# Two-layer transformer block with mixed attention, spatial gating, pooling and convolutional feed-forward

A Trainium2 kernel in Tile, and a series of changes to it. Each change is traced through the code, then its result is given.

The kernel streams the projection and feed-forward weight blocks from HBM into `raw` tiles, and `split_one` turns each into a high part `h` (Scalar) and a remainder `lo` (Vector), both float32r. TensorE multiplies these with split activations, such as `xTh` and `xTl`, in three matmuls per product, accumulating in PSUM banks handed out by `psum()`. Each of the two layers runs a mixer (token projections, two kinds of causal attention, gating and pooling) and a gated feed-forward with a short convolution, each followed by `layer_norm` on the two row halves. Rows 128 to 255 are normalised late, through a returned closure, so that the next stage can start on rows 0 to 127. Tracked data dependencies and the slot counts of the tile tags order the engines, and `weights` requests splits a fixed number of units ahead of use.

## The inputs

The reference program's inputs, by name, type and shape:

~~~text
x: float32 [1, 256, 1024]
w_in: float32 [2, 1024, 2308]
b_forget: float32 [2, 4]
sgu_ln_g: float32 [2, 256]
sgu_ln_b: float32 [2, 256]
sgu_w: float32 [2, 4, 128, 128]
sgu_b: float32 [2, 4, 128]
pool_w: float32 [2, 4, 64, 64]
pool_scale: float32 [2, 256]
w_o: float32 [2, 1024, 1024]
ln1_g: float32 [2, 1024]
ln1_b: float32 [2, 1024]
w_up: float32 [2, 1024, 5632]
conv_w: float32 [2, 3, 5632]
conv_b: float32 [2, 5632]
w_down: float32 [2, 2816, 1024]
ln2_g: float32 [2, 1024]
ln2_b: float32 [2, 1024]
~~~

## The kernel

This version passes the check below.

~~~python
import math
from contextlib import ExitStack
import concourse.bass as bass
import concourse.tile as tile
from concourse import mybir
from concourse._compat import with_exitstack
F32 = mybir.dt.float32
F32R = mybir.dt.float32r
AF = mybir.ActivationFunctionType
ALU = mybir.AluOpType
AX = mybir.AxisListType
P = 128
S = 256
DM = 1024
DEPTH = 2
NKT = DM // P
DFF = 2816
NPAIR = DFF // P
HD = 64
ALPHA = (2 * DEPTH) ** 0.25
LN_EPS = 1e-5
MASK = -(2.0**100)
RAWS = 5
UNITS = 9
AHEAD = 4
NTOK = 3
NSKEW_DN = 6
WU = 1040
W2 = 7
YB = 8
O_ORDER = (4, 5, 2, 3, 6, 7, 0, 1)
DOWN_AFTER = {j: (j - 1,) for j in range(6, NPAIR)}
DOWN_AFTER.update({3: (0,), 4: (1, 2), 5: (3, 4), NPAIR: (NPAIR - 1,)})
CW_COS, CW_SIN, CW_ID, CW_TRI, CW_MASK, CW_INV = 0, 512, 1024, 1152, 1408, 1536
CW = 2048
@with_exitstack
def hybrid_block(ctx, tc, x, xT, wA1, wA2, wA3, wZ, wO, wU, wD, lnp, vecs, sguwT, colp, convp, poolw, consts, out):
    nc = tc.nc
    ctx.enter_context(nc.allow_low_precision("float32r parts of an exact split"))
    cpool = ctx.enter_context(tc.tile_pool(name="cpool", bufs=1))
    wpool = ctx.enter_context(tc.tile_pool(name="wpool", bufs=2))
    apool = ctx.enter_context(tc.tile_pool(name="apool", bufs=2))
    ppool = ctx.enter_context(tc.tile_pool(name="ppool", bufs=8, space=bass.MemoryType.PSUM))
    def psum():
        return ppool.tile([P, 512], F32, tag="ps", name="ps")
    cst = cpool.tile([P, CW], F32, name="cst")
    cos2 = cst[:, CW_COS:CW_COS + 512]
    sin2 = cst[:, CW_SIN:CW_SIN + 512]
    ident = cst[:, CW_ID:CW_ID + P]
    tri = cst[:, CW_TRI:CW_TRI + 256]
    inv = cst[:, CW_INV:CW_INV + 512].rearrange("p (g t) -> p g t", g=2)
    ident_r = cpool.tile([P, P], F32R, name="ident_r")
    mask_r = cpool.tile([P, P], F32R, name="mask_r")
    tri_r = cpool.tile([P, 256], F32R, name="tri_r")
    neghalf = cpool.tile([P, 4], F32, name="neghalf")
    stream = []
    index = {}
    def plan(key, src, width):
        index[key] = len(stream)
        stream.append((src, width))
    for l in range(DEPTH):
        for i in range(4):
            plan((l, "A1", i), wA1[l, i], 1024)
        for i in range(2):
            plan((l, "A2", i), wA2[l, i], 1040)
        for i in range(2):
            plan((l, "A3", i), wA3[l, i], 1024)
        for i in range(10):
            plan((l, "Z", i), wZ[l, i], 1024)
        for i, kt in enumerate(O_ORDER):
            plan((l, "O", kt), wO[l, kt], 1024)
        for j in range(NPAIR + 4):
            if j < NPAIR:
                for c in range(2):
                    plan((l, "U", j, c), wU[l, j, c], 1024)
            for kt in DOWN_AFTER.get(j, ()):
                plan((l, "D", kt), wD[l, kt], 1024)
    units = {}
    loaded = {}
    done = {"dma": 0, "split": 0}
    def load_one(pieces=1):
        i = done["dma"]
        src, width = stream[i]
        raw = wpool.tile([P, WU], F32, tag="raw", name="raw", bufs=RAWS)
        n = width // pieces
        for p in range(pieces):
            nc.sync.dma_start(raw[:, p * n:(p + 1) * n], src[:, p * n:(p + 1) * n])
        loaded[i] = raw
        done["dma"] += 1
    def split_one(pieces=1):
        i = done["split"]
        width = stream[i][1]
        while done["dma"] <= i:
            load_one(pieces)
        raw = loaded.pop(i)
        h = wpool.tile([P, WU], F32R, tag="wh", name="wh", bufs=UNITS)
        lo = wpool.tile([P, WU], F32R, tag="wl", name="wl", bufs=UNITS)
        n = width // pieces
        for p in range(pieces):
            ps = slice(p * n, (p + 1) * n)
            nc.scalar.copy(h[:, ps], raw[:, ps])
            nc.vector.tensor_sub(lo[:, ps], raw[:, ps], h[:, ps].bitcast(F32))
        units[i] = (h, lo)
        done["split"] += 1
        while done["dma"] < min(done["split"] + RAWS, len(stream)):
            load_one()
    def weights(key, ahead=AHEAD):
        i = index[key]
        while done["split"] <= min(i + ahead, len(stream) - 1):
            split_one()
        return units[i]
    xTh = cpool.tile([P, NKT, S], F32R, name="xTh")
    xTl = cpool.tile([P, NKT, S], F32R, name="xTl")
    x_sb = [None, None]
    def load_x():
        for m in range(2):
            x_sb[m] = apool.tile([P, DM], F32, tag=f"x{m}", name=f"x{m}", bufs=1)
            nc.sync.dma_start(x_sb[m], x[m * P:(m + 1) * P, :])
    for g, kn in enumerate((1, 1, 2, 4)):
        k0 = (0, 1, 2, 4)[g]
        ks = slice(k0, k0 + kn)
        xt = wpool.tile([P, WU], F32, tag="raw", name="xt", bufs=RAWS)
        xv = xt[:, :kn * S].rearrange("p (k t) -> p k t", k=kn)
        nc.sync.dma_start(xv, xT[:, ks, :])
        if g == 0:
            load_one(2)
        nc.scalar.copy(xTh[:, ks, :], xv)
        nc.vector.tensor_sub(xTl[:, ks, :], xv, xTh[:, ks, :].bitcast(F32))
        if g == 1:
            split_one(2)
        elif g > 1:
            split_one()
    nc.gpsimd.memset(neghalf, -0.5)
    nc.sync.dma_start(cst, consts)
    weights((0, "A1", 3), 0)
    nc.vector.tensor_copy(ident_r, ident)
    nc.vector.tensor_copy(mask_r, cst[:, CW_MASK:CW_MASK + P])
    nc.vector.tensor_copy(tri_r, tri)
    def bcast_rows(src, n):
        return bass.AP(tensor=src.tensor, offset=src.offset, ap=[[0, P], [1, n]])
    lay = {}
    def load_layer(l):
        d = {}
        d["vec"] = apool.tile([P, 516], F32, tag="vec", name="vec", bufs=1)
        nc.sync.dma_start(d["vec"], bcast_rows(vecs[l], 516))
        d["col"] = apool.tile([P, 6], F32, tag="col", name="col")
        nc.sync.dma_start(d["col"], colp[l])
        d["sw"] = apool.tile([P, 4, P], F32, tag="sw", name="sw", bufs=1)
        nc.sync.dma_start(d["sw"], sguwT[l])
        nc.gpsimd.affine_select(out=d["sw"], in_=d["sw"], pattern=[[0, 4], [1, P]], compare_op=ALU.is_ge,
                                fill=0.0, base=0, channel_multiplier=-1)
        d["pw"] = apool.tile([P, 2, P], F32, tag="pw", name="pw", bufs=1)
        nc.sync.dma_start(d["pw"], poolw[l])
        lay[l] = d
    def load_conv(l):
        cv = apool.tile([P, 4, 2 * NPAIR], F32, tag="conv", name="conv", bufs=1)
        nc.sync.dma_start(cv, convp[l])
        lay[l]["conv"] = cv
    def load_ln(l, which):
        t = apool.tile([P, 2, DM], F32, tag="lnp", name="lnp", bufs=1)
        row = lnp[l, which]
        nc.sync.dma_start(t, bass.AP(tensor=row.tensor, offset=row.offset, ap=[[0, P], [DM, 2], [1, DM]]))
        return t
    def layer_norm(m, acc, ln, final):
        r = apool.tile([P, DM], F32, tag="r", name="r", bufs=1)
        st = apool.tile([P, 2, 6], F32, tag="lnst", name="lnst")
        for n in range(2):
            ns = slice(512 * n, 512 * n + 512)
            nc.vector.scalar_tensor_tensor(r[:, ns], x_sb[m][:, ns], ALPHA, acc[n], op0=ALU.mult, op1=ALU.add)
            nc.vector.bn_stats(st[:, n, :], r[:, ns])
        mv = apool.tile([P, 4], F32, tag="mv", name="mv")
        nc.vector.bn_aggr(mv[:, 0:2], st.rearrange("p a b -> p (a b)"))
        nc.gpsimd.tensor_scalar(mv[:, 2:3], mv[:, 1:2], LN_EPS, None, op0=ALU.add)
        nc.gpsimd.tensor_tensor(mv[:, 3:4], mv[:, 2:3], neghalf[:, 0:1], op=ALU.pow)
        xn = apool.tile([P, DM], F32, tag=f"x{m}", name=f"x{m}", bufs=1)
        for n in range(2):
            ns = slice(512 * n, 512 * n + 512)
            nc.vector.scalar_tensor_tensor(r[:, ns], r[:, ns], mv[:, 0:1], ln[:, 0, ns],
                                           op0=ALU.subtract, op1=ALU.mult)
        for n in range(2):
            ns = slice(512 * n, 512 * n + 512)
            nc.vector.scalar_tensor_tensor(xn[:, ns], r[:, ns], mv[:, 3:4], ln[:, 1, ns],
                                           op0=ALU.mult, op1=ALU.add)
            if final:
                nc.sync.dma_start(out[m * P:(m + 1) * P, ns], xn[:, ns])
        x_sb[m] = xn
        def turn(n):
            tp = psum()
            for k in range(4):
                nc.tensor.transpose(tp[:, k * P:(k + 1) * P], xn[:, 512 * n + k * P:512 * n + (k + 1) * P], ident)
            tv = tp.rearrange("p (k t) -> p k t", k=4)
            ks, ms = slice(4 * n, 4 * n + 4), slice(m * P, (m + 1) * P)
            nc.scalar.copy(xTh[:, ks, ms], tv)
            nc.vector.tensor_sub(xTl[:, ks, ms], tv, xTh[:, ks, ms].bitcast(F32))
        return turn
    def y_transposed(ysb, yh, yl):
        tp = psum()
        for m in range(2):
            nc.tensor.transpose(tp[:, m * P:(m + 1) * P], ysb[:, m, :], ident)
        nc.scalar.copy(yh, tp[:, :S])
        nc.vector.tensor_sub(yl, tp[:, :S], yh.bitcast(F32))
    def mixer(l, norm2):
        d = lay[l]
        vec = d["vec"]
        yT = {}
        for kt in range(NKT):
            yh = apool.tile([P, S], F32R, tag="yh", name="yh", bufs=YB)
            yl = apool.tile([P, S], F32R, tag="yl", name="yl", bufs=YB)
            yT[kt] = (yh, yl)
        V, U, VN = [], [], []
        zf = apool.tile([P, 2, 4], F32, tag="zf", name="zf")
        tok = {}
        def tokens(key, m):
            wd, nk = {"A1": (512, 2), "A2": (260, 4), "A3": (256, 4)}[key]
            ms = slice(m * P, (m + 1) * P)
            acc = psum()
            for k in range(NKT):
                h, lo = weights((l, key, k // nk))
                o = (k % nk) * wd
                wh, wl = h[:, o:o + wd], lo[:, o:o + wd]
                a = acc[:, :wd]
                nc.tensor.matmul(a, xTh[:, k, ms], wh, start=(k == 0), stop=False)
                nc.tensor.matmul(a, xTh[:, k, ms], wl, start=False, stop=False)
                nc.tensor.matmul(a, xTl[:, k, ms], wh, start=False, stop=(k == NKT - 1))
            if key == "A1":
                v = apool.tile([P, 512], F32, tag=f"v{m}", name="v", bufs=1)
                nc.scalar.copy(v, acc)
                V.append(v)
            elif key == "A2":
                u = apool.tile([P, S], F32, tag="u", name="u")
                nc.scalar.activation(u, acc[:, :256], AF.Gelu)
                nc.vector.tensor_add(zf[:, m, :], acc[:, 256:260], vec[:, 512:516])
                U.append(u)
            else:
                gv = apool.tile([P, 4, HD], F32, tag="gv", name="gv")
                nc.scalar.activation(gv.rearrange("p g c -> p (g c)"), acc[:, :256], AF.Gelu)
                st = apool.tile([P, 4, 6], F32, tag="sst", name="sst")
                mv = apool.tile([P, 4, 2], F32, tag="smv", name="smv")
                rs = apool.tile([P, 2, 4], F32, tag="srs", name="srs")
                for g in range(4):
                    nc.vector.bn_stats(st[:, g, :], gv[:, g, :])
                for g in range(4):
                    nc.vector.bn_aggr(mv[:, g, :], st[:, g, :])
                nc.gpsimd.tensor_scalar(rs[:, 0, :], mv[:, :, 1], LN_EPS, None, op0=ALU.add)
                nc.gpsimd.tensor_tensor(rs[:, 1, :], rs[:, 0, :], neghalf, op=ALU.pow)
                for g in range(4):
                    nc.vector.tensor_scalar(gv[:, g, :], gv[:, g, :], mv[:, g, 0:1], rs[:, 1, g:g + 1],
                                            op0=ALU.subtract, op1=ALU.mult)
                gf = gv.rearrange("p g c -> p (g c)")
                nc.gpsimd.tensor_mul(gf, gf, vec[:, 0:256])
                nc.gpsimd.tensor_add(gf, gf, vec[:, 256:512])
                VN.append(gv)
        order = (("A1", 0), ("A1", 1), ("A2", 0), ("A2", 1), ("A3", 0), ("A3", 1))
        if norm2 is not None:
            order = (("A1", 0), ("A2", 0), ("A1", 1), ("A2", 1), ("A3", 0), ("A3", 1))
        for i, (key, m) in enumerate(order):
            tokens(key, m)
            if i == 0 and norm2 is not None:
                turn1 = norm2()
            if i == 1 and norm2 is not None:
                turn1(0)
                turn1(1)
        if norm2 is None:
            load_x()
        zz = zf.rearrange("p m h -> p (m h)")
        nz = apool.tile([P, 8], F32, tag="nz", name="nz")
        w = apool.tile([P, 8], F32, tag="w", name="w")
        t1 = apool.tile([P, 8], F32, tag="t1", name="t1")
        s1 = apool.tile([P, 8], F32, tag="s1", name="s1")
        s2 = apool.tile([P, 8], F32, tag="s2", name="s2")
        pl = apool.tile([P, 8], F32, tag="pl", name="pl")
        nlog = apool.tile([P, 2, 4], F32, tag="nlog", name="nlog")
        nlf = nlog.rearrange("p m h -> p (m h)")
        nh = apool.tile([P, 2, 4], F32R, tag="nh", name="nh")
        nl = apool.tile([P, 2, 4], F32R, tag="nl", name="nl")
        cq = apool.tile([P, 2, 4], F32, tag="cq", name="cq")
        def forget_gates():
            nc.vector.scalar_tensor_tensor(nz, zz, -1.0, zz, op0=ALU.mult, op1=ALU.min)
            nc.scalar.activation(w, nz, AF.Exp)
            nc.vector.tensor_scalar(t1, w, 2.0, None, op0=ALU.add)
            nc.vector.reciprocal(t1, t1)
            nc.vector.tensor_mul(s1, w, t1)
            nc.vector.tensor_mul(s2, s1, s1)
            nc.vector.tensor_scalar(pl, s2, 1.0 / 15, None, op0=ALU.mult)
            for c in (13, 11, 9, 7, 5, 3):
                nc.vector.scalar_tensor_tensor(pl, pl, 1.0 / c, s2, op0=ALU.add, op1=ALU.mult)
            nc.vector.scalar_tensor_tensor(pl, pl, 1.0, s1, op0=ALU.add, op1=ALU.mult)
            nc.vector.tensor_scalar(t1, zz, 0.0, None, op0=ALU.min)
            nc.vector.scalar_tensor_tensor(nlf, pl, 2.0, t1, op0=ALU.mult, op1=ALU.subtract)
            nc.vector.tensor_copy(nh, nlog)
            nc.vector.tensor_sub(nl, nlog, nh.bitcast(F32))
        def cumulate():
            cps = psum()
            nc.tensor.matmul(cps[:, 0:4], tri[:, 0:P], nlog[:, 0, :], start=True, stop=True)
            nc.tensor.matmul(cps[:, 4:8], tri[:, P:2 * P], nlog[:, 0, :], start=True, stop=False)
            nc.tensor.matmul(cps[:, 4:8], tri[:, 0:P], nlog[:, 1, :], start=False, stop=True)
            nc.vector.tensor_scalar(cq.rearrange("p m h -> p (m h)"), cps[:, 0:8], -1.0, None, op0=ALU.mult)
        yc = [apool.tile([P, 2, P], F32, tag="yc", name="yc") for _ in range(2)]
        def gating():
            for m in range(2):
                ps = psum()
                for g in range(4):
                    gs = slice(g * HD, (g + 1) * HD)
                    nc.tensor.matmul(ps[:, gs], d["sw"][:, g, :], VN[m][:, g, :], start=True, stop=True)
                for g in range(4):
                    gs = slice(g * HD, (g + 1) * HD)
                    nc.vector.scalar_tensor_tensor(yc[g // 2][:, m, (g % 2) * HD:(g % 2 + 1) * HD], ps[:, gs],
                                                   d["col"][:, g:g + 1], U[m][:, gs], op0=ALU.add, op1=ALU.mult)
        def gating_out():
            for kt in range(2):
                y_transposed(yc[kt], *yT[4 + kt])
        zacc = {}
        def feature(i, c):
            if c == 0:
                zacc[i] = psum()
            h, lo = weights((l, "Z", 2 * i + c))
            a = zacc[i][:, c * S:(c + 1) * S]
            for k in range(NKT):
                wh, wl = h[:, k * P:(k + 1) * P], lo[:, k * P:(k + 1) * P]
                nc.tensor.matmul(a, wh, xTh[:, k, :], start=(k == 0), stop=False)
                nc.tensor.matmul(a, wh, xTl[:, k, :], start=False, stop=False)
                nc.tensor.matmul(a, wl, xTh[:, k, :], start=False, stop=(k == NKT - 1))
        att = {}
        def rotary(i, z_i):
            acc = zacc[z_i]
            z = apool.tile([P, 512], F32, tag="w2", name="zrot", bufs=W2)
            nc.scalar.copy(z, acc)
            sw = apool.tile([P, 512], F32, tag="w2", name="swp", bufs=W2)
            nc.vector.stream_shuffle(sw, z, [(q + 8) % 16 if q < 16 else q for q in range(32)])
            nc.gpsimd.tensor_mul(sw, sw, sin2)
            qk = apool.tile([P, 2, S], F32, tag="w2", name="qk", bufs=W2)
            qf = qk.rearrange("p a t -> p (a t)")
            nc.vector.tensor_mul(qf, acc, cos2)
            nc.vector.tensor_add(qf, qf, sw)
            att[0, i] = {"qk": qk}
        def forget(i, z_i):
            acc = zacc[z_i]
            qk = apool.tile([P, 2, S], F32, tag="w2", name="qk", bufs=W2)
            nc.scalar.mul(qk[:, 0, :], acc[:, :S], HD ** -0.5)
            nc.scalar.copy(qk[:, 1, :], acc[:, S:])
            att[1, i] = {"qk": qk}
        def scores(mx, i):
            t = att[mx, i]
            qk = t["qk"]
            nm = apool.tile([P, 2, 2], F32, tag="nm", name="nm")
            sm = t["sm"] = apool.tile([P, 2, 2], F32, tag="sm", name="sm")
            sc = []
            for hh in range(2):
                rows = slice(hh * HD, (hh + 1) * HD)
                ps = psum()
                sc.append(ps)
                for m in range(2):
                    o, n = (0, P) if m == 0 else (P, 2 * P)
                    a, dg = ps[:, o:o + n], ps[:, o + n - P:o + n]
                    nc.tensor.matmul(a, qk[rows, 0, m * P:(m + 1) * P], qk[rows, 1, 0:n], start=True, stop=False)
                    if mx == 1:
                        for part in (nh, nl):
                            hd = 2 * i + hh
                            nc.tensor.matmul(a, part[:, 0, hd:hd + 1].to_broadcast([P, P]), tri_r[:, 0:n],
                                             start=False, stop=False)
                            if m == 1:
                                nc.tensor.matmul(dg, part[:, 1, hd:hd + 1].to_broadcast([P, P]), tri_r[:, 0:P],
                                                 start=False, stop=False)
                    nc.tensor.matmul(dg, ident_r, mask_r, start=False, stop=True)
                for m in range(2):
                    o, n = (0, P) if m == 0 else (P, 2 * P)
                    nc.vector.reduce_max(nm[:, m, hh:hh + 1], ps[:, o:o + n], axis=AX.X, negate=True)
            if mx == 1:
                cqv = cq[:, :, 2 * i:2 * i + 2]
                nm2 = apool.tile([P, 2, 2], F32, tag="nm2", name="nm2")
                nc.vector.tensor_sub(nm2, nm, cqv)
                nc.vector.tensor_add(nm2, nm2, cqv)
                nm = nm2
            t["pr"] = []
            for hh in range(2):
                pr = apool.tile([P, 384], F32, tag="pr", name="pr", bufs=3)
                for m in range(2):
                    o, n = (0, P) if m == 0 else (P, 2 * P)
                    nc.scalar.activation(pr[:, o:o + n], sc[hh][:, o:o + n], AF.Exp, bias=nm[:, m, hh:hh + 1],
                                         scale=1.0, accum_out=sm[:, m, hh:hh + 1])
                t["pr"].append(pr)
        def turned(mx, i):
            t = att[mx, i]
            t["pt"] = []
            for hh in range(2):
                tp = psum()
                for b in range(3):
                    nc.tensor.transpose(tp[:, b * P:(b + 1) * P], t["pr"][hh][:, b * P:(b + 1) * P], ident)
                pt = apool.tile([P, 384], F32, tag="pt", name="pt")
                nc.scalar.copy(pt, tp[:, :384])
                t["pt"].append(pt)
        def values(mx, i):
            t = att[mx, i]
            yps = psum()
            for hh in range(2):
                pt = t["pt"][hh]
                vs = slice(256 * mx + HD * (2 * i + hh), 256 * mx + HD * (2 * i + hh + 1))
                y0 = yps[:, hh * HD:(hh + 1) * HD]
                y1 = yps[:, P + hh * HD:P + (hh + 1) * HD]
                nc.tensor.matmul(y0, pt[:, 0:P], V[0][:, vs], start=True, stop=True)
                nc.tensor.matmul(y1, pt[:, P:2 * P], V[0][:, vs], start=True, stop=False)
                nc.tensor.matmul(y1, pt[:, 2 * P:3 * P], V[1][:, vs], start=False, stop=True)
            ri = apool.tile([P, 4], F32, tag="ri", name="ri")
            nc.vector.reciprocal(ri, t["sm"].rearrange("p m h -> p (m h)"))
            ysb = t["y"] = apool.tile([P, 2, P], F32, tag="ysb", name="ysb")
            nc.vector.tensor_tensor(ysb.rearrange("p m (h c) -> p (m h) c", h=2),
                                    yps[:, :256].rearrange("p (a c) -> p a c", c=HD),
                                    ri[:, :, None].to_broadcast([P, 4, HD]), op=ALU.mult)
        def attended(mx, i):
            y_transposed(att[mx, i]["y"], *yT[2 * mx + i])
        pool = {}
        def pooling(z_i):
            acc = zacc[z_i]
            W = 16 + S
            pp = apool.tile([P, 2, W], F32, tag="w2", name="pp", bufs=W2)
            nc.gpsimd.memset(pp[:, :, 0:16], 0.0)
            nc.scalar.copy(pp[:, :, 16:], acc.rearrange("p (a t) -> p a t", a=2))
            a2 = apool.tile([P, 2, W], F32, tag="w2", name="a2", bufs=W2)
            a4 = apool.tile([P, 2, W], F32, tag="w2", name="a4", bufs=W2)
            a8 = apool.tile([P, 2, W], F32, tag="w2", name="a8", bufs=W2)
            a16 = a8[:, 1, :]
            a8 = a8[:, 0, :]
            nc.gpsimd.tensor_add(a2[:, :, 1:], pp[:, :, 1:], pp[:, :, :W - 1])
            nc.gpsimd.tensor_add(a4[:, :, 3:], a2[:, :, 3:], a2[:, :, 1:W - 2])
            nc.gpsimd.tensor_add(a8[:, 7:], a4[:, 1, 7:], a4[:, 1, 3:W - 4])
            nc.gpsimd.tensor_add(a16[:, 16:], a8[:, 16:], a8[:, 8:W - 8])
            po = pool["po"] = apool.tile([P, 2, S], F32, tag="w2", name="po", bufs=W2)
            lo, hi = slice(0, HD), slice(HD, P)
            nc.gpsimd.tensor_mul(po[lo, 0, :], a2[lo, 0, 16:], inv[lo, 0, :])
            nc.gpsimd.tensor_mul(po[hi, 0, :], a4[hi, 0, 16:], inv[hi, 0, :])
            nc.gpsimd.tensor_mul(po[lo, 1, :], a8[lo, 16:], inv[lo, 1, :])
            nc.gpsimd.tensor_mul(po[hi, 1, :], a16[hi, 16:], inv[hi, 1, :])
            nc.gpsimd.tensor_sub(po, po, pp[:, :, 16:])
        def pool_out():
            ps = psum()
            for g in range(2):
                nc.tensor.matmul(ps[:, g * S:(g + 1) * S], d["pw"][:, g, :], pool["po"][:, g, :], start=True, stop=True)
            for g in range(2):
                yd = apool.tile([P, S], F32, tag="yd", name="yd", bufs=1)
                nc.vector.tensor_scalar(yd, ps[:, g * S:(g + 1) * S], d["col"][:, 4 + g:5 + g], None, op0=ALU.mult)
                yh, yl = yT[6 + g]
                nc.scalar.copy(yh, yd)
                nc.vector.tensor_sub(yl, yd, yh.bitcast(F32))
        oacc = {}
        def project(kt, ms):
            h, lo = weights((l, "O", kt))
            yh, yl = yT[kt]
            for m in ms:
                for n in range(2):
                    if (m, n) not in oacc:
                        oacc[m, n] = psum()
                first, last = kt == O_ORDER[0], kt == O_ORDER[-1]
                sl = slice(m * P, (m + 1) * P)
                for n in range(2):
                    ns = slice(512 * n, 512 * n + 512)
                    nc.tensor.matmul(oacc[m, n], yh[:, sl], h[:, ns], start=first, stop=False)
                    nc.tensor.matmul(oacc[m, n], yh[:, sl], lo[:, ns], start=False, stop=False)
                    nc.tensor.matmul(oacc[m, n], yl[:, sl], h[:, ns], start=False, stop=last)
        both = (0, 1)
        feature(0, 0)
        forget_gates()
        feature(0, 1)
        pooling(0)
        feature(1, 0)
        cumulate()
        feature(1, 1)
        forget(0, 1)
        gating()
        feature(2, 0)
        scores(1, 0)
        gating_out()
        feature(2, 1)
        forget(1, 2)
        turned(1, 0)
        feature(3, 0)
        values(1, 0)
        scores(1, 1)
        feature(3, 1)
        rotary(0, 3)
        attended(1, 0)
        turned(1, 1)
        feature(4, 0)
        values(1, 1)
        scores(0, 0)
        feature(4, 1)
        rotary(1, 4)
        attended(1, 1)
        turned(0, 0)
        pool_out()
        project(4, both)
        values(0, 0)
        project(5, both)
        attended(0, 0)
        scores(0, 1)
        project(2, both)
        turned(0, 1)
        project(3, both)
        values(0, 1)
        for kt in (6, 7):
            project(kt, (0,))
        attended(0, 1)
        for kt in (0, 1):
            project(kt, (0,))
        load_conv(l)
        ln = load_ln(l, 0)
        turn0 = layer_norm(0, [oacc[0, 0], oacc[0, 1]], ln, False)
        for i, kt in enumerate((6, 7, 0, 1)):
            project(kt, (1,))
            if i >= 2:
                turn0(i - 2)
        return lambda: layer_norm(1, [oacc[1, 0], oacc[1, 1]], ln, False)
    def ffn(l, norm1):
        cv = lay[l]["conv"]
        acc = {}
        pss, toks, gs = {}, {}, {}
        def up_tokens(j, m):
            ps = psum()
            ms = slice(m * P, (m + 1) * P)
            for k in range(NKT):
                h, lo = weights((l, "U", j, k // 4))
                wh, wl = h[:, (k % 4) * S:(k % 4 + 1) * S], lo[:, (k % 4) * S:(k % 4 + 1) * S]
                a = ps[:, :S]
                nc.tensor.matmul(a, xTh[:, k, ms], wh, start=(k == 0), stop=False)
                nc.tensor.matmul(a, xTh[:, k, ms], wl, start=False, stop=False)
                nc.tensor.matmul(a, xTl[:, k, ms], wh, start=False, stop=(k == NKT - 1))
            t = apool.tile([P, S], F32, tag="tk", name="tk", bufs=NTOK + 1)
            nc.scalar.copy(t, ps[:, :S])
            toks[j, m] = t
        def turn(j):
            ps = pss[j] = psum()
            for c in range(2):
                for m in range(2):
                    nc.tensor.transpose(ps[:, c * S + m * P:c * S + (m + 1) * P], toks[j, m][:, c * P:(c + 1) * P], ident)
        def up(j):
            ps = pss[j] = psum()
            for c in range(2):
                h, lo = weights((l, "U", j, c))
                a = ps[:, c * S:(c + 1) * S]
                for k in range(NKT):
                    wh, wl = h[:, k * P:(k + 1) * P], lo[:, k * P:(k + 1) * P]
                    nc.tensor.matmul(a, wh, xTh[:, k, :], start=(k == 0), stop=False)
                    nc.tensor.matmul(a, wh, xTl[:, k, :], start=False, stop=False)
                    nc.tensor.matmul(a, wl, xTh[:, k, :], start=False, stop=(k == NKT - 1))
        def gate(j):
            ps = pss[j]
            t = []
            for c in range(2):
                ch = j + c * NPAIR
                a = apool.tile([P, S], F32, tag=f"cv{c}", name="cva")
                z = ps[:, c * S:(c + 1) * S]
                nc.scalar.activation(a, z, AF.Identity, bias=cv[:, 3, ch:ch + 1], scale=cv[:, 2, ch:ch + 1])
                nc.vector.scalar_tensor_tensor(a[:, 1:], z[:, :S - 1], cv[:, 1, ch:ch + 1], a[:, 1:],
                                               op0=ALU.mult, op1=ALU.add)
                nc.vector.scalar_tensor_tensor(a[:, 2:], z[:, :S - 2], cv[:, 0, ch:ch + 1], a[:, 2:],
                                               op0=ALU.mult, op1=ALU.add)
                t.append(a)
            nc.scalar.activation(t[0], t[0], AF.Silu)
            nc.vector.tensor_mul(t[1], t[0], t[1])
            gh = apool.tile([P, S], F32R, tag="yh", name="gh", bufs=YB)
            gl = apool.tile([P, S], F32R, tag="yl", name="gl", bufs=YB)
            nc.scalar.copy(gh, t[1])
            nc.vector.tensor_sub(gl, t[1], gh.bitcast(F32))
            gs[j] = gh, gl
        def down(j, m):
            h, lo = weights((l, "D", j))
            ms = slice(m * P, (m + 1) * P)
            gh, gl = gs[j]
            for n in range(2):
                if (m, n) not in acc:
                    acc[m, n] = psum()
            for n in range(2):
                ns = slice(512 * n, 512 * n + 512)
                nc.tensor.matmul(acc[m, n], gh[:, ms], h[:, ns], start=(j == 0), stop=False)
                nc.tensor.matmul(acc[m, n], gh[:, ms], lo[:, ns], start=False, stop=False)
                nc.tensor.matmul(acc[m, n], gl[:, ms], h[:, ns], start=False, stop=(j == NPAIR - 1))
        for j in range(NTOK):
            up_tokens(j, 0)
            if j == 0:
                turn1 = norm1()
                ln = load_ln(l, 1)
            if j == NTOK - 1:
                turn1(0)
                turn1(1)
        for j in range(NTOK):
            up_tokens(j, 1)
            if j >= 1:
                turn(j - 1)
                gate(j - 1)
        late = []
        for j in range(NTOK, NPAIR):
            up(j)
            if j == NTOK:
                turn(NTOK - 1)
                gate(NTOK - 1)
            gate(j)
            for kt in DOWN_AFTER.get(j, ()):
                down(kt, 0)
                if kt < NPAIR - NSKEW_DN:
                    down(kt, 1)
                else:
                    late.append(kt)
        if l + 1 < DEPTH:
            load_layer(l + 1)
        for kt in late[:2]:
            down(kt, 1)
        last = NPAIR - 1
        down(last, 0)
        turn0 = layer_norm(0, [acc[0, 0], acc[0, 1]], ln, l == DEPTH - 1)
        rest = late[2:] + [last]
        for i, kt in enumerate(rest):
            down(kt, 1)
            if l + 1 < DEPTH and i >= len(rest) - 2:
                turn0(i - len(rest) + 2)
        return lambda: layer_norm(1, [acc[1, 0], acc[1, 1]], ln, l == DEPTH - 1)
    load_layer(0)
    norm2 = None
    for l in range(DEPTH):
        norm1 = mixer(l, norm2)
        norm2 = ffn(l, norm1)
    norm2()
def _constants(np):
    c = np.zeros((P, CW), np.float32)
    pos = np.arange(S, dtype=np.float64)
    half = HD // 8
    freq = 500000.0 ** (-np.arange(0, 2 * half, 2, dtype=np.float64) / (2 * half))
    ang = (pos[None, :].astype(np.float32) * freq[:, None].astype(np.float32)).astype(np.float64)
    cos, sin = np.ones((HD, S)), np.zeros((HD, S))
    cos[:half] = cos[half:2 * half] = np.cos(ang)
    sin[:half], sin[half:2 * half] = -np.sin(ang), np.sin(ang)
    for h in range(2):
        rows = slice(h * HD, (h + 1) * HD)
        c[rows, CW_COS:CW_COS + S], c[rows, CW_COS + S:CW_COS + 2 * S] = cos / 8, cos
        c[rows, CW_SIN:CW_SIN + S], c[rows, CW_SIN + S:CW_SIN + 2 * S] = sin / 8, sin
    c[:, CW_ID:CW_ID + P] = np.eye(P)
    i = np.arange(P)
    c[:, CW_TRI:CW_TRI + P] = i[:, None] <= i[None, :]
    c[:, CW_TRI + P:CW_TRI + 2 * P] = 1.0
    c[:, CW_MASK:CW_MASK + P] = np.where(i[None, :] <= i[:, None], 0.0, MASK)
    for g, win in enumerate((2, 4, 8, 16)):
        cnt = np.minimum(np.arange(S) + 1, win)
        o = CW_INV + (g // 2) * S
        c[(g % 2) * HD:(g % 2 + 1) * HD, o:o + S] = 1.0 / cnt
    return c
def _layout(np, a):
    L = DEPTH
    f = {k: np.asarray(v) for k, v in a.items()}
    w = f["w_in"].reshape(L, NKT, P, -1).transpose(0, 2, 1, 3)
    aq, ak, av, bq, bk, bv, bf, cu, cv, dp = np.split(w, list(np.cumsum([256] * 6 + [4] + [256] * 2)), axis=3)
    c = np.ascontiguousarray
    g1 = np.concatenate([av, bv], 3).reshape(L, P, 4, 2 * 512).transpose(0, 2, 1, 3)
    up = f["w_up"].reshape(L, NKT, P, 2, NPAIR, P)
    wU = up.transpose(0, 4, 3, 2, 1, 5).reshape(L, NPAIR, 2, P, -1).copy()
    tok = up[:, :, :, :, :NTOK].reshape(L, 2, 4, P, 2, NTOK, P)
    wU[:, :NTOK] = tok.transpose(0, 5, 1, 3, 2, 4, 6).reshape(L, NTOK, 2, P, -1)
    d = {
        "x": f["x"].reshape(S, DM),
        "xT": f["x"].reshape(S, NKT, P).transpose(2, 1, 0),
        "wA1": g1,
        "wA2": np.concatenate([cu, bf], 3).reshape(L, P, 2, 4 * 260).transpose(0, 2, 1, 3),
        "wA3": cv.reshape(L, P, 2, 4 * 256).transpose(0, 2, 1, 3),
        "wZ": np.stack([t[..., i * P:(i + 1) * P].reshape(L, P, -1) for t, i in (
            (dp, 0), (dp, 1), (bq, 0), (bk, 0), (bq, 1), (bk, 1), (aq, 0), (ak, 0), (aq, 1), (ak, 1))], 1),
        "wO": f["w_o"].reshape(L, NKT, P, DM),
        "wU": wU,
        "wD": f["w_down"].reshape(L, NPAIR, P, DM),
        "lnp": np.stack([f["ln1_g"], f["ln1_b"], f["ln2_g"], f["ln2_b"]], 1).reshape(L, 2, 2, DM),
        "vecs": np.concatenate([f["sgu_ln_g"], f["sgu_ln_b"], f["b_forget"]], 1),
        "sguwT": f["sgu_w"].transpose(0, 3, 1, 2),
        "colp": np.concatenate([f["sgu_b"].transpose(0, 2, 1), f["pool_scale"].reshape(L, 2, P).transpose(0, 2, 1)], 2),
        "convp": np.concatenate([f["conv_w"], f["conv_b"][:, None]], 1).reshape(L, 4, 2 * NPAIR, P).transpose(0, 3, 1, 2),
    }
    pw = np.zeros((L, P, 2, P), np.float32)
    for g in range(4):
        r = slice((g % 2) * HD, (g % 2 + 1) * HD)
        pw[:, r, g // 2, r] = f["pool_w"][:, g]
    d["poolw"] = pw
    d["consts"] = _constants(np)
    return {k: c(v) for k, v in d.items()}
def kernel(**inputs):
    import numpy as _np
    import concourse.bacc as _bacc
    import concourse.tile as _tile
    from concourse.bass_utils import run_bass_kernel_spmd as _run
    nc = _bacc.Bacc("TRN2", target_bir_lowering=False, num_devices=1)
    arrays, args = {}, []
    for name, a in _layout(_np, inputs).items():
        arrays[f"in_{name}_dram"] = a
        args.append(nc.dram_tensor(f"in_{name}_dram", a.shape, F32, kind="ExternalInput").ap())
    args.append(nc.dram_tensor("out_0_dram", (S, DM), F32, kind="ExternalOutput").ap())
    with _tile.TileContext(nc) as tc:
        hybrid_block(tc, *args)
    r = _run(nc, [arrays], core_ids=[0])
    return r.results[0]["out_0_dram"].reshape(1, S, DM)
~~~

## The check

Each version is built for the chip and then run in the instruction-level simulator with its race detector on. The run must end, and the outputs must be finite and agree with the reference within bounds. A version can fail by a data race (a PSUM bank conflict among them), a semaphore race, a deadlock, NaN or inf, wrong values, a read of memory that it has not written, or a refusal by the build. The simulator fills memory that was never written with NaN and refuses most reads of bytes that still belong to an earlier tile. Tile gives a tile its slot at its first write; tiles of one tag take their slots in the order in which the code first writes them, while other ready work may be reordered; a deadlock over slots is found when the kernel is built.

## Change 1, to the kernel above

~~~diff
--- before.py
+++ after.py
@@ -116,11 +116,10 @@
         for m in range(2):
             x_sb[m] = apool.tile([P, DM], F32, tag=f"x{m}", name=f"x{m}", bufs=1)
             nc.sync.dma_start(x_sb[m], x[m * P:(m + 1) * P, :])
-    for g, kn in enumerate((1, 1, 2, 4)):
-        k0 = (0, 1, 2, 4)[g]
+    for g, (k0, kn) in enumerate(((0, 1), (1, 1), (2, 2), (4, 2), (6, 2))):
         ks = slice(k0, k0 + kn)
-        xt = wpool.tile([P, WU], F32, tag="raw", name="xt", bufs=RAWS)
-        xv = xt[:, :kn * S].rearrange("p (k t) -> p k t", k=kn)
+        xt = apool.tile([P, 2, S], F32, tag="w2", name="xt", bufs=W2)
+        xv = xt[:, :kn, :]
         nc.sync.dma_start(xv, xT[:, ks, :])
         if g == 0:
             load_one(2)
~~~

The change loads `xT` in five pieces instead of four and puts each `xt` piece in a `w2` slot of `apool` rather than a `raw` slot of `wpool`. Two things are to be checked: whether the `w2` slots holding `xt` are free for the mixer's later tiles once `xTh` and `xTl` are written, and whether the extra `split_one` call keeps `raw`, `wh` and `wl` tiles within their slots.

Each `xt` tile is `[P, 2, S]` F32, 2,048 bytes per partition, against 2,176 for `pp`, one of the largest `w2` tiles, so the slots keep their size. The five pieces cover k tiles 0 to 7 once, and every read goes through `xv`, which spans only the `kn` tiles that the DMA wrote. Five tiles meet `W2 = 7`, so no `xT` load waits for a `w2` slot. Their readers are one `nc.scalar.copy` into `xTh` and one `nc.vector.tensor_sub` into `xTl`, which wait for nothing in the mixer. `pp` and `a2` can use the two spare slots, and later tiles get slots that these reads give back.

`raw` now holds weights alone. `split_one(2)` at `g == 1` splits unit 0 and loads units 1 to 5, five tiles for `RAWS = 5`. The calls at `g` 2, 3 and 4 split units 1, 2 and 3, and each loads one unit into the slot that its split frees. That makes four `wh` and four `wl` tiles of nine, and `weights((0, "A1", 3), 0)` finds `done["split"]` at 4 and adds none.

Verdict: it passes the check.

Result: the version passed the check.

## Change 2, to the kernel above

~~~diff
--- before.py
+++ after.py
@@ -1,5 +1,5 @@
 import math
-from contextlib import ExitStack
+from contextlib import ExitStack, nullcontext
 import concourse.bass as bass
 import concourse.tile as tile
 from concourse import mybir
@@ -22,7 +22,7 @@
 MASK = -(2.0**100)
 RAWS = 5
 UNITS = 9
-AHEAD = 4
+AHEAD = 3
 NTOK = 3
 NSKEW_DN = 6
 WU = 1040
@@ -78,6 +78,9 @@
     units = {}
     loaded = {}
     done = {"dma": 0, "split": 0}
+    behind = [None]
+    def fence():
+        return tc.issue_after(behind[0].ins) if behind[0] is not None else nullcontext()
     def load_one(pieces=1):
         i = done["dma"]
         src, width = stream[i]
@@ -179,8 +182,8 @@
                                            op0=ALU.subtract, op1=ALU.mult)
         for n in range(2):
             ns = slice(512 * n, 512 * n + 512)
-            nc.vector.scalar_tensor_tensor(xn[:, ns], r[:, ns], mv[:, 3:4], ln[:, 1, ns],
-                                           op0=ALU.mult, op1=ALU.add)
+            behind[0] = nc.vector.scalar_tensor_tensor(xn[:, ns], r[:, ns], mv[:, 3:4], ln[:, 1, ns],
+                                                       op0=ALU.mult, op1=ALU.add)
             if final:
                 nc.sync.dma_start(out[m * P:(m + 1) * P, ns], xn[:, ns])
         x_sb[m] = xn
@@ -210,18 +213,21 @@
         V, U, VN = [], [], []
         zf = apool.tile([P, 2, 4], F32, tag="zf", name="zf")
         tok = {}
-        def tokens(key, m):
+        def tokens(key, ms):
             wd, nk = {"A1": (512, 2), "A2": (260, 4), "A3": (256, 4)}[key]
-            ms = slice(m * P, (m + 1) * P)
-            acc = psum()
+            accs = {m: psum() for m in ms}
             for k in range(NKT):
                 h, lo = weights((l, key, k // nk))
                 o = (k % nk) * wd
                 wh, wl = h[:, o:o + wd], lo[:, o:o + wd]
-                a = acc[:, :wd]
-                nc.tensor.matmul(a, xTh[:, k, ms], wh, start=(k == 0), stop=False)
-                nc.tensor.matmul(a, xTh[:, k, ms], wl, start=False, stop=False)
-                nc.tensor.matmul(a, xTl[:, k, ms], wh, start=False, stop=(k == NKT - 1))
+                for m in ms:
+                    a, t = accs[m][:, :wd], slice(m * P, (m + 1) * P)
+                    nc.tensor.matmul(a, xTh[:, k, t], wh, start=(k == 0), stop=False)
+                    nc.tensor.matmul(a, xTh[:, k, t], wl, start=False, stop=False)
+                    nc.tensor.matmul(a, xTl[:, k, t], wh, start=False, stop=(k == NKT - 1))
+            for m in ms:
+                token_results(key, m, accs[m])
+        def token_results(key, m, acc):
             if key == "A1":
                 v = apool.tile([P, 512], F32, tag=f"v{m}", name="v", bufs=1)
                 nc.scalar.copy(v, acc)
@@ -250,16 +256,19 @@
                 nc.gpsimd.tensor_mul(gf, gf, vec[:, 0:256])
                 nc.gpsimd.tensor_add(gf, gf, vec[:, 256:512])
                 VN.append(gv)
-        order = (("A1", 0), ("A1", 1), ("A2", 0), ("A2", 1), ("A3", 0), ("A3", 1))
-        if norm2 is not None:
-            order = (("A1", 0), ("A2", 0), ("A1", 1), ("A2", 1), ("A3", 0), ("A3", 1))
-        for i, (key, m) in enumerate(order):
-            tokens(key, m)
-            if i == 0 and norm2 is not None:
-                turn1 = norm2()
-            if i == 1 and norm2 is not None:
-                turn1(0)
-                turn1(1)
+        if norm2 is None:
+            for key in ("A1", "A2", "A3"):
+                tokens(key, (0, 1))
+        else:
+            tokens("A1", (0,))
+            turn1 = norm2()
+            tokens("A2", (0,))
+            turn1(0)
+            turn1(1)
+            tokens("A1", (1,))
+            tokens("A2", (1,))
+            tokens("A3", (0,))
+            tokens("A3", (1,))
         if norm2 is None:
             load_x()
         zz = zf.rearrange("p m h -> p (m h)")
@@ -688,6 +697,7 @@
         args.append(nc.dram_tensor(f"in_{name}_dram", a.shape, F32, kind="ExternalInput").ap())
     args.append(nc.dram_tensor("out_0_dram", (S, DM), F32, kind="ExternalOutput").ap())
     with _tile.TileContext(nc) as tc:
-        hybrid_block(tc, *args)
+        with tc.manual_schedule(engines={mybir.EngineType.PE}):
+            hybrid_block(tc, *args)
     r = _run(nc, [arrays], core_ids=[0])
     return r.results[0]["out_0_dram"].reshape(1, S, DM)
~~~

The change keeps TensorE in program order, lowers `AHEAD` to 3, has the first layer's `tokens` share each weight tile between both row halves, and adds an uncalled `fence`. Two things are to be checked: whether `wh` and `wl` tiles split ahead always get slots before TensorE's next matmul needs them, and whether the interleaved groups in `accs` accumulate separately within the `psum()` slots.

`weights` splits through position `i + 3`, and a pair of `wh` and `wl` slots returns after the last matmul that reads it. Layer 0's `tokens` uses each unit for both halves at once, so none is kept. Pressure is highest where a second half returns to the units. `up_tokens(2, 0)` reaches six `U` units for `j` 0 to 2, two for `j` 3 and `D` 0: nine. Layer 1's `tokens("A2", (0,))` reaches four `A1`, two `A2`, two `A3` and one `Z`: nine. At `down(20, 0)`, `D` 16 to 21 and two `A1` units make eight. `UNITS = 9` covers all three, so matmuls already written free every slot that is asked for.

Each `accs[m]` is `[P, 512]` F32, a whole 2 KiB bank. The Trainium skill, "PSUM — Partial Sum Buffer", states that a group's first matmul clears written bits only in its own bank, so interleaving leaves both sums intact. The three keys take six tiles of eight, and `token_results` reads each without needing a later matmul. `fence` has no caller.

Verdict: it passes the check.

Result: the version passed the check.

## Change 3, to the kernel above

~~~diff
--- before.py
+++ after.py
@@ -688,6 +688,7 @@
         args.append(nc.dram_tensor(f"in_{name}_dram", a.shape, F32, kind="ExternalInput").ap())
     args.append(nc.dram_tensor("out_0_dram", (S, DM), F32, kind="ExternalOutput").ap())
     with _tile.TileContext(nc) as tc:
-        hybrid_block(tc, *args)
+        with tc.manual_schedule():
+            hybrid_block(tc, *args)
     r = _run(nc, [arrays], core_ids=[0])
     return r.results[0]["out_0_dram"].reshape(1, S, DM)
~~~

The change wraps the whole kernel in `tc.manual_schedule()`, so that every engine issues its instructions in the order the code writes them. Two things are to be checked: whether each startup `xt` load gets a `raw` slot without waiting for a split written after it, and whether each `wh` and `wl` write gets its slot without waiting for matmuls that need a later `turn1` copy.

At `g == 1`, `split_one(2)` sets `done["split"]` to 1 and loads until `done["dma"]` is 6, which is units 1 to 5. The two earlier `xt` pieces and unit 0 have their reads written above, so these loads take all `RAWS = 5` slots. The next `raw` tile is the `xt` of `g == 2`. A slot returns only after a unit's `nc.scalar.copy(h[:, ps], raw[:, ps])` and subtraction, and unit 1's stand in the `split_one()` that ends `g == 2`. Scalar must first issue `nc.scalar.copy(xTh[:, ks, :], xv)`. The `xt` DMA waits for a slot, the slot for unit 1's split, the split for that copy, and the copy for the DMA. Units 2 to 5 are split later still, so the circle is closed.

The second place holds another circle. `up_tokens(2, 0)` with `AHEAD = 4` requests ten units for nine slots. The tenth waits for `up_tokens(0, 1)` to finish with the first, which needs `turn1` copies written behind the tenth's copy on Scalar. Startup comes first in every engine's order, so the build stops at `xt`.

Verdict: it deadlocks.

Result: the version deadlocked.

~~~text
DeadlockException: Deadlock detected!
Tile xt_103 (needed by I-104, InstDMACopy from kernel.py::124) is waiting for a slot of tag 'raw' of pool 'wpool' (bufs=5); all of that tag's slots are held by raw_101, raw_93, raw_95, raw_97, raw_99.
If the tiles on a line above must be live at the same time, raise bufs= for their tag or give some of them another tag.
  line 690, in kernel: with _tile.TileContext(nc) as tc:
~~~

## Change 4, on top of change 2

~~~diff
--- before.py
+++ after.py
@@ -102,7 +102,8 @@
         for p in range(pieces):
             ps = slice(p * n, (p + 1) * n)
             nc.scalar.copy(h[:, ps], raw[:, ps])
-            nc.vector.tensor_sub(lo[:, ps], raw[:, ps], h[:, ps].bitcast(F32))
+            with fence():
+                nc.vector.tensor_sub(lo[:, ps], raw[:, ps], h[:, ps].bitcast(F32))
         units[i] = (h, lo)
         done["split"] += 1
         while done["dma"] < min(done["split"] + RAWS, len(stream)):
@@ -119,11 +120,10 @@
         for m in range(2):
             x_sb[m] = apool.tile([P, DM], F32, tag=f"x{m}", name=f"x{m}", bufs=1)
             nc.sync.dma_start(x_sb[m], x[m * P:(m + 1) * P, :])
-    for g, kn in enumerate((1, 1, 2, 4)):
-        k0 = (0, 1, 2, 4)[g]
+    for g, (k0, kn) in enumerate(((0, 1), (1, 1), (2, 2), (4, 2), (6, 2))):
         ks = slice(k0, k0 + kn)
-        xt = wpool.tile([P, WU], F32, tag="raw", name="xt", bufs=RAWS)
-        xv = xt[:, :kn * S].rearrange("p (k t) -> p k t", k=kn)
+        xt = apool.tile([P, 2, S], F32, tag="w2", name="xt", bufs=W2)
+        xv = xt[:, :kn, :]
         nc.sync.dma_start(xv, xT[:, ks, :])
         if g == 0:
             load_one(2)
@@ -182,8 +182,8 @@
                                            op0=ALU.subtract, op1=ALU.mult)
         for n in range(2):
             ns = slice(512 * n, 512 * n + 512)
-            behind[0] = nc.vector.scalar_tensor_tensor(xn[:, ns], r[:, ns], mv[:, 3:4], ln[:, 1, ns],
-                                                       op0=ALU.mult, op1=ALU.add)
+            nc.vector.scalar_tensor_tensor(xn[:, ns], r[:, ns], mv[:, 3:4], ln[:, 1, ns],
+                                           op0=ALU.mult, op1=ALU.add)
             if final:
                 nc.sync.dma_start(out[m * P:(m + 1) * P, ns], xn[:, ns])
         x_sb[m] = xn
~~~

The change puts `split_one`'s subtraction under `fence()`, removes `layer_norm`'s assignment to `behind[0]`, and loads `xT` in five pieces through `w2` slots. Two things are to be checked: whether the subtractions into `lo` are correctly ordered under what `fence()` returns with `behind[0]` as it now stands, and whether the `xt` tiles give up their `w2` slots before the mixer's tiles need them.

`behind = [None]` is now the only statement that sets the entry, since the assignment in `layer_norm` is gone. Every call of `fence()` therefore returns `nullcontext()` and adds no edge. The subtraction reads `raw`, written by the load, and `h`, written by `nc.scalar.copy`; it writes `lo`, which the matmuls read. Those tracked dependencies, with the release of a `wl` slot after its last matmul, order it completely, and Vector is not among the engines held to written order.

The `xt` tiles take five of `W2 = 7` slots, at 2,048 bytes each against 2,176 for `pp`. The pieces cover k tiles 0 to 7, and reads stay within `xt[:, :kn, :]`, which the DMA filled. One Scalar copy and one Vector subtraction read each piece, and both wait only for startup work, so five slots return whatever the mixer does. The loop makes four splits, four units of nine, and each load into `raw` takes an unused slot or one freed by a split written before it, with at most five units unsplit.

Verdict: it passes the check.

Result: the version passed the check.

## Change 5, on top of change 4

~~~diff
--- before.py
+++ after.py
@@ -20,19 +20,20 @@
 ALPHA = (2 * DEPTH) ** 0.25
 LN_EPS = 1e-5
 MASK = -(2.0**100)
-RAWS = 5
-UNITS = 9
-AHEAD = 3
+RAWS = 4
+UNITS = 10
+AHEAD = 5
 NTOK = 3
 NSKEW_DN = 6
 WU = 1040
 W2 = 7
 YB = 8
 O_ORDER = (4, 5, 2, 3, 6, 7, 0, 1)
-DOWN_AFTER = {j: (j - 1,) for j in range(6, NPAIR)}
-DOWN_AFTER.update({3: (0,), 4: (1, 2), 5: (3, 4), NPAIR: (NPAIR - 1,)})
-CW_COS, CW_SIN, CW_ID, CW_TRI, CW_MASK, CW_INV = 0, 512, 1024, 1152, 1408, 1536
+DOWN_AFTER = {j: (j - 1,) for j in range(6, NPAIR - 2)}
+DOWN_AFTER.update({3: (0,), 4: (1, 2), 5: (3, 4), NPAIR - 2: (), NPAIR - 1: (NPAIR - 3, NPAIR - 2), NPAIR: (NPAIR - 1,)})
+CW_COS, CW_SIN, CW_INV, CW_ID, CW_TRI, CW_MASK = 0, 512, 1024, 1536, 1664, 1920
 CW = 2048
+CW_KEPT = CW_TRI
 @with_exitstack
 def hybrid_block(ctx, tc, x, xT, wA1, wA2, wA3, wZ, wO, wU, wD, lnp, vecs, sguwT, colp, convp, poolw, consts, out):
     nc = tc.nc
@@ -43,11 +44,10 @@
     ppool = ctx.enter_context(tc.tile_pool(name="ppool", bufs=8, space=bass.MemoryType.PSUM))
     def psum():
         return ppool.tile([P, 512], F32, tag="ps", name="ps")
-    cst = cpool.tile([P, CW], F32, name="cst")
+    cst = cpool.tile([P, CW_KEPT], F32, name="cst")
     cos2 = cst[:, CW_COS:CW_COS + 512]
     sin2 = cst[:, CW_SIN:CW_SIN + 512]
     ident = cst[:, CW_ID:CW_ID + P]
-    tri = cst[:, CW_TRI:CW_TRI + 256]
     inv = cst[:, CW_INV:CW_INV + 512].rearrange("p (g t) -> p g t", g=2)
     ident_r = cpool.tile([P, P], F32R, name="ident_r")
     mask_r = cpool.tile([P, P], F32R, name="mask_r")
@@ -78,6 +78,7 @@
     units = {}
     loaded = {}
     done = {"dma": 0, "split": 0}
+    depth = [1]
     behind = [None]
     def fence():
         return tc.issue_after(behind[0].ins) if behind[0] is not None else nullcontext()
@@ -106,7 +107,7 @@
                 nc.vector.tensor_sub(lo[:, ps], raw[:, ps], h[:, ps].bitcast(F32))
         units[i] = (h, lo)
         done["split"] += 1
-        while done["dma"] < min(done["split"] + RAWS, len(stream)):
+        while done["dma"] < min(done["split"] + depth[0], len(stream)):
             load_one()
     def weights(key, ahead=AHEAD):
         i = index[key]
@@ -120,25 +121,33 @@
         for m in range(2):
             x_sb[m] = apool.tile([P, DM], F32, tag=f"x{m}", name=f"x{m}", bufs=1)
             nc.sync.dma_start(x_sb[m], x[m * P:(m + 1) * P, :])
-    for g, (k0, kn) in enumerate(((0, 1), (1, 1), (2, 2), (4, 2), (6, 2))):
+    def load_xT(k0, kn):
         ks = slice(k0, k0 + kn)
         xt = apool.tile([P, 2, S], F32, tag="w2", name="xt", bufs=W2)
         xv = xt[:, :kn, :]
         nc.sync.dma_start(xv, xT[:, ks, :])
-        if g == 0:
-            load_one(2)
+        return ks, xv
+    def split_xT(ks, xv):
         nc.scalar.copy(xTh[:, ks, :], xv)
         nc.vector.tensor_sub(xTl[:, ks, :], xv, xTh[:, ks, :].bitcast(F32))
-        if g == 1:
-            split_one(2)
-        elif g > 1:
+    first = load_xT(0, 1)
+    load_one(2)
+    split_xT(*first)
+    split_one(2)
+    for k0, kn in ((1, 1), (2, 2), (4, 2), (6, 2)):
+        split_xT(*load_xT(k0, kn))
+        if k0 >= 2:
             split_one()
     nc.gpsimd.memset(neghalf, -0.5)
-    nc.sync.dma_start(cst, consts)
     weights((0, "A1", 3), 0)
-    nc.vector.tensor_copy(ident_r, ident)
-    nc.vector.tensor_copy(mask_r, cst[:, CW_MASK:CW_MASK + P])
-    nc.vector.tensor_copy(tri_r, tri)
+    depth[0] = RAWS
+    nc.sync.dma_start(cst, consts[:, :CW_KEPT])
+    once = apool.tile([P, 384], F32, tag="w2", name="once", bufs=W2)
+    nc.sync.dma_start(once, consts[:, CW_KEPT:])
+    nc.scalar.copy(ident_r, ident)
+    nc.scalar.copy(tri_r, once[:, :256])
+    nc.scalar.copy(mask_r, once[:, 256:])
+    tri = tri_r.bitcast(F32)
     def bcast_rows(src, n):
         return bass.AP(tensor=src.tensor, offset=src.offset, ap=[[0, P], [1, n]])
     lay = {}
@@ -165,32 +174,30 @@
         nc.sync.dma_start(t, bass.AP(tensor=row.tensor, offset=row.offset, ap=[[0, P], [DM, 2], [1, DM]]))
         return t
     def layer_norm(m, acc, ln, final):
-        r = apool.tile([P, DM], F32, tag="r", name="r", bufs=1)
+        r = x_sb[m]
         st = apool.tile([P, 2, 6], F32, tag="lnst", name="lnst")
         for n in range(2):
             ns = slice(512 * n, 512 * n + 512)
-            nc.vector.scalar_tensor_tensor(r[:, ns], x_sb[m][:, ns], ALPHA, acc[n], op0=ALU.mult, op1=ALU.add)
+            nc.vector.scalar_tensor_tensor(r[:, ns], r[:, ns], ALPHA, acc[n], op0=ALU.mult, op1=ALU.add)
             nc.vector.bn_stats(st[:, n, :], r[:, ns])
         mv = apool.tile([P, 4], F32, tag="mv", name="mv")
         nc.vector.bn_aggr(mv[:, 0:2], st.rearrange("p a b -> p (a b)"))
         nc.gpsimd.tensor_scalar(mv[:, 2:3], mv[:, 1:2], LN_EPS, None, op0=ALU.add)
         nc.gpsimd.tensor_tensor(mv[:, 3:4], mv[:, 2:3], neghalf[:, 0:1], op=ALU.pow)
-        xn = apool.tile([P, DM], F32, tag=f"x{m}", name=f"x{m}", bufs=1)
         for n in range(2):
             ns = slice(512 * n, 512 * n + 512)
             nc.vector.scalar_tensor_tensor(r[:, ns], r[:, ns], mv[:, 0:1], ln[:, 0, ns],
                                            op0=ALU.subtract, op1=ALU.mult)
         for n in range(2):
             ns = slice(512 * n, 512 * n + 512)
-            nc.vector.scalar_tensor_tensor(xn[:, ns], r[:, ns], mv[:, 3:4], ln[:, 1, ns],
-                                           op0=ALU.mult, op1=ALU.add)
+            behind[0] = nc.vector.scalar_tensor_tensor(r[:, ns], r[:, ns], mv[:, 3:4], ln[:, 1, ns],
+                                                       op0=ALU.mult, op1=ALU.add)
             if final:
-                nc.sync.dma_start(out[m * P:(m + 1) * P, ns], xn[:, ns])
-        x_sb[m] = xn
+                nc.sync.dma_start(out[m * P:(m + 1) * P, ns], r[:, ns])
         def turn(n):
             tp = psum()
             for k in range(4):
-                nc.tensor.transpose(tp[:, k * P:(k + 1) * P], xn[:, 512 * n + k * P:512 * n + (k + 1) * P], ident)
+                nc.tensor.transpose(tp[:, k * P:(k + 1) * P], r[:, 512 * n + k * P:512 * n + (k + 1) * P], ident)
             tv = tp.rearrange("p (k t) -> p k t", k=4)
             ks, ms = slice(4 * n, 4 * n + 4), slice(m * P, (m + 1) * P)
             nc.scalar.copy(xTh[:, ks, ms], tv)
@@ -471,9 +478,9 @@
         feature(0, 1)
         pooling(0)
         feature(1, 0)
-        cumulate()
         feature(1, 1)
         forget(0, 1)
+        cumulate()
         gating()
         feature(2, 0)
         scores(1, 0)
~~~

The change resizes the weight buffers, activates `fence()`, normalises in place in `x_sb[m]`, repacks the constants, and moves the last `down` steps and `cumulate()`. Two things are to be checked: whether fenced splits get `wh` and `wl` slots with `AHEAD` 5, `UNITS` 10 and TensorE in program order, and whether each reader of `r` gets its intended value before the next in-place write.

Counted from `U` 0, `up_tokens(2, 0)` asks for position 5 + 5: eleven units against `UNITS = 10`. The eleventh, for `j` 4, waits for a pair that `up_tokens(0, 1)` returns. Those matmuls need only units already split and the `turn1` results, which Scalar and Vector may issue first, and `up(4)` is the eleventh's first reader. Layer 1's `tokens("A2", (0,))` likewise leaves only `Z` 2 waiting, for the second `A1` pass. At `down(20, 0)`, `D` 16 to 21 and four `A1` units make ten. Every recorded operation rests on matmuls whose units were split before it, so no fence edge closes a circle.

In `layer_norm`, the subtracting write needs `mv`, which needs both `bn_stats` reads. The transposes of `turn` are written before the next norm of the same `m`, whose write waits for them. `cumulate()` still precedes `scores(1, 0)`, the first reader of `cq`.

The pools need about 24.5, 97.5 and 82.6 KiB per partition, within the 208 KiB that the Trainium skill, "SBUF — State Buffer", gives as usable.

Verdict: it passes the check.

Result: the version passed the check.

## Change 6, on top of change 4

~~~diff
--- before.py
+++ after.py
@@ -20,19 +20,20 @@
 ALPHA = (2 * DEPTH) ** 0.25
 LN_EPS = 1e-5
 MASK = -(2.0**100)
-RAWS = 5
-UNITS = 9
-AHEAD = 3
+RAWS = 4
+UNITS = 10
+AHEAD = 5
 NTOK = 3
 NSKEW_DN = 6
 WU = 1040
 W2 = 7
 YB = 8
 O_ORDER = (4, 5, 2, 3, 6, 7, 0, 1)
-DOWN_AFTER = {j: (j - 1,) for j in range(6, NPAIR)}
-DOWN_AFTER.update({3: (0,), 4: (1, 2), 5: (3, 4), NPAIR: (NPAIR - 1,)})
-CW_COS, CW_SIN, CW_ID, CW_TRI, CW_MASK, CW_INV = 0, 512, 1024, 1152, 1408, 1536
+DOWN_AFTER = {j: (j - 1,) for j in range(6, NPAIR - 2)}
+DOWN_AFTER.update({3: (0,), 4: (1, 2), 5: (3, 4), NPAIR - 2: (), NPAIR - 1: (NPAIR - 3, NPAIR - 2), NPAIR: (NPAIR - 1,)})
+CW_COS, CW_SIN, CW_INV, CW_ID, CW_TRI, CW_MASK = 0, 512, 1024, 1536, 1664, 1920
 CW = 2048
+CW_KEPT = CW_TRI
 @with_exitstack
 def hybrid_block(ctx, tc, x, xT, wA1, wA2, wA3, wZ, wO, wU, wD, lnp, vecs, sguwT, colp, convp, poolw, consts, out):
     nc = tc.nc
@@ -43,11 +44,10 @@
     ppool = ctx.enter_context(tc.tile_pool(name="ppool", bufs=8, space=bass.MemoryType.PSUM))
     def psum():
         return ppool.tile([P, 512], F32, tag="ps", name="ps")
-    cst = cpool.tile([P, CW], F32, name="cst")
+    cst = cpool.tile([P, CW_KEPT], F32, name="cst")
     cos2 = cst[:, CW_COS:CW_COS + 512]
     sin2 = cst[:, CW_SIN:CW_SIN + 512]
     ident = cst[:, CW_ID:CW_ID + P]
-    tri = cst[:, CW_TRI:CW_TRI + 256]
     inv = cst[:, CW_INV:CW_INV + 512].rearrange("p (g t) -> p g t", g=2)
     ident_r = cpool.tile([P, P], F32R, name="ident_r")
     mask_r = cpool.tile([P, P], F32R, name="mask_r")
@@ -78,6 +78,7 @@
     units = {}
     loaded = {}
     done = {"dma": 0, "split": 0}
+    depth = [1]
     behind = [None]
     def fence():
         return tc.issue_after(behind[0].ins) if behind[0] is not None else nullcontext()
@@ -106,7 +107,7 @@
                 nc.vector.tensor_sub(lo[:, ps], raw[:, ps], h[:, ps].bitcast(F32))
         units[i] = (h, lo)
         done["split"] += 1
-        while done["dma"] < min(done["split"] + RAWS, len(stream)):
+        while done["dma"] < min(done["split"] + depth[0], len(stream)):
             load_one()
     def weights(key, ahead=AHEAD):
         i = index[key]
@@ -120,25 +121,33 @@
         for m in range(2):
             x_sb[m] = apool.tile([P, DM], F32, tag=f"x{m}", name=f"x{m}", bufs=1)
             nc.sync.dma_start(x_sb[m], x[m * P:(m + 1) * P, :])
-    for g, (k0, kn) in enumerate(((0, 1), (1, 1), (2, 2), (4, 2), (6, 2))):
+    def load_xT(k0, kn):
         ks = slice(k0, k0 + kn)
         xt = apool.tile([P, 2, S], F32, tag="w2", name="xt", bufs=W2)
         xv = xt[:, :kn, :]
         nc.sync.dma_start(xv, xT[:, ks, :])
-        if g == 0:
-            load_one(2)
+        return ks, xv
+    def split_xT(ks, xv):
         nc.scalar.copy(xTh[:, ks, :], xv)
         nc.vector.tensor_sub(xTl[:, ks, :], xv, xTh[:, ks, :].bitcast(F32))
-        if g == 1:
-            split_one(2)
-        elif g > 1:
+    first = load_xT(0, 1)
+    load_one(2)
+    split_xT(*first)
+    split_one(2)
+    for k0, kn in ((1, 1), (2, 2), (4, 2), (6, 2)):
+        split_xT(*load_xT(k0, kn))
+        if k0 >= 2:
             split_one()
     nc.gpsimd.memset(neghalf, -0.5)
-    nc.sync.dma_start(cst, consts)
     weights((0, "A1", 3), 0)
-    nc.vector.tensor_copy(ident_r, ident)
-    nc.vector.tensor_copy(mask_r, cst[:, CW_MASK:CW_MASK + P])
-    nc.vector.tensor_copy(tri_r, tri)
+    depth[0] = RAWS
+    nc.sync.dma_start(cst, consts[:, :CW_KEPT])
+    once = apool.tile([P, 384], F32, tag="w2", name="once", bufs=W2)
+    nc.sync.dma_start(once, consts[:, CW_KEPT:])
+    nc.scalar.copy(ident_r, ident)
+    nc.scalar.copy(tri_r, once[:, :256])
+    nc.scalar.copy(mask_r, once[:, 256:])
+    tri = tri_r.bitcast(F32)
     def bcast_rows(src, n):
         return bass.AP(tensor=src.tensor, offset=src.offset, ap=[[0, P], [1, n]])
     lay = {}
@@ -165,32 +174,30 @@
         nc.sync.dma_start(t, bass.AP(tensor=row.tensor, offset=row.offset, ap=[[0, P], [DM, 2], [1, DM]]))
         return t
     def layer_norm(m, acc, ln, final):
-        r = apool.tile([P, DM], F32, tag="r", name="r", bufs=1)
+        r = x_sb[m]
         st = apool.tile([P, 2, 6], F32, tag="lnst", name="lnst")
         for n in range(2):
             ns = slice(512 * n, 512 * n + 512)
-            nc.vector.scalar_tensor_tensor(r[:, ns], x_sb[m][:, ns], ALPHA, acc[n], op0=ALU.mult, op1=ALU.add)
+            nc.vector.scalar_tensor_tensor(r[:, ns], r[:, ns], ALPHA, acc[n], op0=ALU.mult, op1=ALU.add)
             nc.vector.bn_stats(st[:, n, :], r[:, ns])
         mv = apool.tile([P, 4], F32, tag="mv", name="mv")
         nc.vector.bn_aggr(mv[:, 0:2], st.rearrange("p a b -> p (a b)"))
         nc.gpsimd.tensor_scalar(mv[:, 2:3], mv[:, 1:2], LN_EPS, None, op0=ALU.add)
         nc.gpsimd.tensor_tensor(mv[:, 3:4], mv[:, 2:3], neghalf[:, 0:1], op=ALU.pow)
-        xn = apool.tile([P, DM], F32, tag=f"x{m}", name=f"x{m}", bufs=1)
         for n in range(2):
             ns = slice(512 * n, 512 * n + 512)
             nc.vector.scalar_tensor_tensor(r[:, ns], r[:, ns], mv[:, 0:1], ln[:, 0, ns],
                                            op0=ALU.subtract, op1=ALU.mult)
         for n in range(2):
             ns = slice(512 * n, 512 * n + 512)
-            nc.vector.scalar_tensor_tensor(xn[:, ns], r[:, ns], mv[:, 3:4], ln[:, 1, ns],
-                                           op0=ALU.mult, op1=ALU.add)
+            behind[0] = nc.vector.scalar_tensor_tensor(r[:, ns], r[:, ns], mv[:, 3:4], ln[:, 1, ns],
+                                                       op0=ALU.mult, op1=ALU.add)
             if final:
-                nc.sync.dma_start(out[m * P:(m + 1) * P, ns], xn[:, ns])
-        x_sb[m] = xn
+                nc.sync.dma_start(out[m * P:(m + 1) * P, ns], r[:, ns])
         def turn(n):
             tp = psum()
             for k in range(4):
-                nc.tensor.transpose(tp[:, k * P:(k + 1) * P], xn[:, 512 * n + k * P:512 * n + (k + 1) * P], ident)
+                nc.tensor.transpose(tp[:, k * P:(k + 1) * P], r[:, 512 * n + k * P:512 * n + (k + 1) * P], ident)
             tv = tp.rearrange("p (k t) -> p k t", k=4)
             ks, ms = slice(4 * n, 4 * n + 4), slice(m * P, (m + 1) * P)
             nc.scalar.copy(xTh[:, ks, ms], tv)
@@ -697,7 +704,6 @@
         args.append(nc.dram_tensor(f"in_{name}_dram", a.shape, F32, kind="ExternalInput").ap())
     args.append(nc.dram_tensor("out_0_dram", (S, DM), F32, kind="ExternalOutput").ap())
     with _tile.TileContext(nc) as tc:
-        with tc.manual_schedule(engines={mybir.EngineType.PE}):
-            hybrid_block(tc, *args)
+        hybrid_block(tc, *args)
     r = _run(nc, [arrays], core_ids=[0])
     return r.results[0]["out_0_dram"].reshape(1, S, DM)
~~~

The change resizes the weight buffers, activates `fence()`, normalises in place in `x_sb[m]`, repacks the constants, regroups the last `down` steps, and returns TensorE to the scheduler. Two things are to be checked: whether fenced splits always get `wh` and `wl` slots with `AHEAD` 5 and `UNITS` 10, and whether each reader of `r` gets its intended value before the next in-place write.

`fence()` ties a subtraction to a norm already traced, and that norm's matmuls, from `project` or `down`, use units split before it, so the edges run backwards only. At `up_tokens(2, 0)` the window of 5 reaches eleven units, from `U` 0 to both halves of `U` 4, for ten slots. The last waits for the first `U` 0 pair, which `up_tokens(0, 1)` releases using units in hand and `turn1` results that carry no fence. In layer 1, `Z` 2 waits the same way for `A1`'s second pass. Neither unit is read before that release. `down(20, 0)` holds `D` 16 to 21 and four `A1` units, exactly ten.

`bn_stats` reads both halves of `r` before `mv` lets the subtracting write run. The `turn` transposes and the final output DMA read `r` after its last write; the next norm's write waits for the transposes, and no norm follows the DMA. The constants split at column 1,664, and `once` holds the other 384.

About 204.6 KiB per partition fits the 208 KiB usable by the Trainium skill, "SBUF — State Buffer".

Verdict: it passes the check.

Result: the version passed the check.
